# A change to a kernel

A Trainium2 kernel in raw Bass. Each change is traced through the code before it is run; then its result is given, and at the end why.

## The inputs

From the reference program:

~~~python
D_MODEL = 1024
BATCH = 1
SEQ = 512
DEPTH = 1
DEC_BATCH = 8
DEC_SEQ = 4
PAST_LEN = 256
PAGE_SIZE = 128
RET_HEADS = 4
RET_DK = 128
RET_DV = 128
RET_WIDTH = RET_HEADS * RET_DV
RET_CHUNK = 128
MOBA_HEADS = 8
MOBA_DH = 64
MOBA_WIDTH = MOBA_HEADS * MOBA_DH
MOBA_BLOCK = 256
MOBA_TOPK = 3
MOBA_QBLOCK = 128
N_GROUPS = 4
EXPERTS_PER_GROUP = 8
N_EXPERTS = N_GROUPS * EXPERTS_PER_GROUP
EXPERT_TOPK = 2
EXPERT_HIDDEN = 128
ALPHA = (2 * DEPTH) ** 0.25
BETA = (8 * DEPTH) ** -0.25
LN_EPS = 1e-5
W_IN = 4 * RET_WIDTH + 3 * MOBA_WIDTH + 2 * D_MODEL
kernel_name = "hybrid_retention_moba_hmoe_step"
F32 = jnp.float32
~~~

The reference program's inputs, by name, type and shape:

~~~text
x_prompt: float32 [1, 512, 1024]
x_sample: float32 [8, 4, 1024]
cache_k: float32 [1, 20, 128, 8, 64]
cache_v: float32 [1, 20, 128, 8, 64]
state_ret: float32 [1, 8, 4, 128, 128]
page_table: int32 [8, 2]
w_in: float32 [1, 1024, 5632]
b_merge: float32 [1, 2048]
gn_g: float32 [1, 512]
w_br_ret: float32 [1, 512, 1024]
w_br_moba: float32 [1, 512, 1024]
w_out: float32 [1, 1024, 1024]
ln1_g: float32 [1, 1024]
ln1_b: float32 [1, 1024]
w_router_group: float32 [1, 1024, 4]
b_router_group: float32 [1, 4]
w_router_expert: float32 [1, 4, 1024, 8]
b_router_expert: float32 [1, 4, 8]
w_exp_gate: float32 [1, 32, 1024, 128]
w_exp_up: float32 [1, 32, 1024, 128]
w_exp_down: float32 [1, 32, 128, 1024]
ln2_g: float32 [1, 1024]
ln2_b: float32 [1, 1024]
~~~

## The kernel

This version passes the check below. Parts that the changes do not touch are left out, as marked.

~~~python
from contextlib import ExitStack
import numpy as np
import concourse.bass as bass
from concourse import mybir
F32 = mybir.dt.float32
F32R = mybir.dt.float32r
I32 = mybir.dt.int32
U32 = mybir.dt.uint32
ALU = mybir.AluOpType
ACT = mybir.ActivationFunctionType
AX = mybir.AxisListType.X
P = 128
D = 1024
KD = D // P
NP, NS = 512, 32
T = NP + NS
HALF = T // 2
TT = NP // P + 1
SB, SL = 8, 4
# ... lines 20 to 23 left out
NE, NG, EPG = 32, 4, 8
CAP = 64
PAIRS = NE // 2
SLOTS = 12
OVT = (2 * T) // CAP + 1
OVP = (OVT + 1) // 2
COLS = PAIRS + OVP
EVEN = COLS + COLS % 2
EMPTY = 2048
ROW0 = 2 * NP + CAP + NS
# ... lines 34 to 41 left out
_CW = [("ident", P), ("dist", 512),
# ... lines 43 to 45 left out
       ("before", P), ("ones", P), ("iota", P), ("fold2", CAP), ("i4", NG), ("i8", EPG), ("e64", NE), ("tokid", 2 * TT), ("valid", TT), ("iv", OVT), ("eps", 1)]
# ... lines 47 to 52 left out
def constants():
# ... lines 54 to 61 left out
    put("iota", P, np.tile(p, (P, 1)))
# ... lines 63 to 65 left out
    ks = float(P) ** -0.5
# ... lines 67 to 79 left out
    s_of, h_of, q_of = p // NS, p % NS // SL, p % SL
    slope = np.array(SLOPES)[h_of]
    past = slope[:, None] * (np.arange(PAST)[None, :] - (PAST + q_of)[:, None])
    new = [np.where((j[None, :] // SL == 4 * g + s_of[:, None]) & (q_of[:, None] >= j[None, :] % SL),
# ... lines 84 to 86 left out
    put("fold", P, (s_of * SL + q_of)[:, None] == np.arange(4 * SL)[None, :])
    put("fold2", P, p[:, None] % CAP == np.arange(CAP)[None, :])
    put("i4", P, np.tile(np.arange(NG), (P, 1)))
    put("i8", P, np.tile(np.arange(EPG), (P, 1)))
    put("e64", P, np.tile(CAP * np.arange(NE), (P, 1)))
    tok = p[:, None] + P * np.arange(TT)[None, :]
    put("tokid", P, np.stack([np.where(tok < T, tok + c_ * T - EMPTY, 0) for c_ in range(2)], 1))
# ... lines 94 to 99 left out
        self.eng, self.sem, self.n = eng, sem, 0
# ... lines 101 to 108 left out
def hybrid_step(nc, xT_d, x_d, w_tiles, w_out_d, w_router, b_router, b_merge, gn_g, ln1_g, ln1_b, ln2_g, ln2_b,
# ... lines 110 to 112 left out
    with ExitStack() as ctx:
        def sb(name, shape, dt=F32):
            return ctx.enter_context(nc.sbuf_tensor(name, shape, dt))
        def sem(name):
            return ctx.enter_context(nc.semaphore(name))
# ... lines 118 to 137 left out
            return arena[0:rows, base:base + a * b].rearrange("p (a b) -> p a b", a=a)
        pt = tile3(OM, 2, 1280)
        tm = arena[:, TM:TM + 5 * 2560].rearrange("p (g t n) -> p g t n", g=5, t=TT)
        xT = tile3(XT, KD, T)
        fm = tile3(FM, 16, T)
        rk_t, rv_t, rg_t, mv_t = (tm[:, g] for g in (RK, RV, RG, MV))
        x_tm = tile3(0, TT, D)
        def expert(s):
            if s >= 8:
                return (cst[:, P:P + EW], scratch[:, 2048:2048 + EW],
                        w_ring[:, :, :].rearrange("p a n -> p (a n)")[:, 0:EW], arena[:, 0:EW])[s - 8]
            at = RING + (s + 5) % 8 * EW
            return arena[:, at:at + EW]
        xa_hi, xa_lo = under(0, [("xa_hi", [P, KD, T]), ("xa_lo", [P, KD, T])])
        oh_lo, oh_hi = under(0, [("slot_in_pair", [P, 2 * TT, P]), ("pair_of_slot", [P, 2 * TT, EVEN])])
        earlier, = under(6912, [("earlier", [P, 2 * P])])
        sel_t, = under(4096, [("selected", [P, TT, NE])])
        sel = sel_t[:]
        wo_late, m_hi = under(0, [("w_out_late", [P, 3, 2, D]), ("merged_hi", [P, 2, KD, P])])
        work = sb("work", [P, 2 * KD * T])
        def wo_part(k, lo):
            return wo_early[:, k, lo, :] if k < 5 else wo_late[:, k - 5, lo, :]
        def wo_raw(k):
            return arena[:, WO + (2 * k + 1) * D:WO + (2 * k + 2) * D] if k < 5 else work[:, (2 * k - 9) * D:(2 * k - 8) * D]
        merged = tile3(XT, KD, T)
        kv_s = tile3(XT, 4, 1024)
        rst = arena[:, XT + 4096:XT + 4352].rearrange("p (u v) -> p u v", u=2)
        xgT = work[:, 2048:4096].rearrange("p (u k t) -> p u k t", u=2, k=KD)
        yo = work[:, 4352:6400].rearrange("p (u n) -> p u n", u=2)
# ... lines 167 to 172 stand in the diff
        xg = [work[:, 0:1024], work[:, 1024:2048], w_ring[:, 3, :], work[:, 7168:8192]]
        w_hi2, w_lo2 = under(CO["cmask"][0], [("w_hi2", [P, D]), ("w_lo2", [P, D])])
        assert CO["cmask"][0] + 2 * D <= CO["sdecay"][0]
        cst = sb("cst", [P, NCONST])
        wr = sb("wr", [P, KD, NG + NE])
        br = sb("br", [P, NG + NE])
        bm = sb("bm", [P, 16])
        w_hi0, w_lo0 = under(3072, [("w_hi0", [P, D]), ("w_lo0", [P, D])])
        w_hi, w_lo = [w_hi0, w_hi1, w_hi2], [w_lo0, w_lo1, w_lo2]
        scratch = sb("scratch", [P, 5120])
        small = sb("small", [P, 2, 9])
        lg_m = scratch[:, 0:2560].rearrange("p (u n) -> p u n", u=2)
        sd = scratch[:, 2560:3584].rearrange("p (u n) -> p u n", u=2)
        past_st = cst[:, CO["room"][0]:CO["room"][0] + 6 * P].rearrange("p (u c v) -> p u c v", u=2, c=3)
        qbd = scratch[:, 3840:4864].rearrange("p (c q) -> p c q", c=4)
        qds = scratch[:, 4864:4992].rearrange("p (h q) -> p h q", h=RH)
        sds = scratch[:, 4992:5120].rearrange("p (h q) -> p h q", h=RH)
        st = tile3(TM, 16, P)
        om_s = arena[:, TM + 2048:TM + 2560]
        bt = w_ring[:, 2, :].rearrange("p (u n) -> p u n", u=2)
        vm = w_ring[:, 3, 0:512].rearrange("p (s v) -> p s v", s=4)
        qm = w_ring[:, 3, 512:1024].rearrange("p (s h q) -> p s h q", s=4, h=RH)
        spare = FM + 16 * T
        kd4, rv4, rg4, xs = (arena[:, spare + n * P:spare + (n + 1) * P] for n in range(4))
        pt_n = tile3(spare + 512, 3, P)
        oTs = tile3(spare + 896, 4, NS)
        lg_s = sb("lg_s", [P, NS + PAST])
        scaled_id = lg_s[:, 0:P]
        stack_s = lg_s[0:3 * NS, P:P + NS]
# ... lines 202 to 209 left out
        rtr = work[:, 4096:6400]
        logs = work[:, 6700:6700 + TT * 36].rearrange("p (t n) -> p t n", t=TT)
# ... lines 212 to 222 left out
        past_f, tok_f, sixty_f = (work[:, at:at + COLS] for at in (6656, 6688, 6720))
# ... lines 224 to 229 left out
        ps = ctx.enter_context(nc.psum_tensor("ps", [P, 8, 512], F32))
        def C(name, rows=P):
            o, w = CO[name]
            return cst[0:rows, o:o + w]
        ident = C("ident")
# ... lines 235 to 282 left out
        s_gsq = sem("group_std_ready")
        s_gn = sem("branch_rows_ready")
        s_ot = sem("branch_transposed")
        s_otc = sem("branch_copied")
        s_cgs = sem("gates_ready")
        s_cbu = sem("branches_used")
        s_mg = sem("merged_ready")
        s_wo = [sem(f"w_out_loaded{k}") for k in range(KD)]
        s_woh = sem("w_out_high_parts")
        s_wol = sem("w_out_low_parts")
        s_mh = sem("merged_high_parts")
        s_ml = sem("merged_low_parts")
        s_x = sem("x_rows_loaded")
        s_ln1 = sem("ln1_loaded")
        s_ln2 = sem("ln2_loaded")
        s_yh = sem("sample_y_half_done")
        s_xh = sem("sample_x1_half_ready")
        s_y = sem("y_done")
        s_yu = sem("y_used")
        s_var = sem("variance_ready")
        s_std = sem("std_ready")
        s_x1 = sem("x1_ready")
        s_x1s = sem("x1_stored")
        s_x1t = sem("x1_transposed")
        s_x1c = sem("x1_copied")
        s_lg = sem("router_logits_ready")
        s_gexp_i = sem("router_exp_in")
        s_gexp = sem("router_exp_done")
        s_tri = sem("rank_matrices_ready")
# ... lines 312 to 317 stand in the diff
        s_e = [sem(f"expert_gate_up_loaded{s}") for s in range(SLOTS)]
        s_ed = [sem(f"expert_down_loaded{s}") for s in range(SLOTS)]
        s_gx = [sem(f"tokens_gathered{u}") for u in range(4)]
        s_xt = sem("tokens_transposed")
        s_xc = sem("tokens_copied")
        s_gu = sem("gate_up_done")
        s_sl = sem("silu_done")
        s_h = sem("hidden_ready")
        s_ht = sem("hidden_transposed")
        s_hc = sem("hidden_copied")
        s_dn = sem("down_done")
        s_ye = sem("expert_rows_evacuated")
        s_ys = [sem(f"expert_rows_stored{u}") for u in range(2)]
        s_ovi = sem("overflow_index_ready")
        s_ovg = sem("overflow_gathered")
        s_ovw = sem("overflow_weights")
        s_ovs = sem("overflow_stored")
        s_ovd = sem("overflow_row_done")
        s_yl = sem("last_rows_evacuated")
        s_row = sem("slot_rows_ready")
        s_yg = [sem(f"rows_loaded{t}") for t in range(TT)]
        s_wt = sem("choice_weights_ready")
        s_wc = sem("choice_weights_stacked")
        s_dg = sem("weight_diagonals_ready")
        s_fz = sem("rows_summed")
        s_cen = sem("rows_centred")
        s_rs = sem("row_scales_ready")
        s_nrm = sem("rows_scaled")
        s_fin = sem("final_ready")
# ... lines 347 to 365 left out
        ORDER = ([("S", ("inner",))] + moba(0) + [("S", ("samp", 0))] + O("cross", 0) + inv(0) + skv(0)
                 + [("R", ("samp", 0))] + turned_head(0, 0) + ret(0) + turned_head(0, 1)
                 + moba(1) + O("pv", 0) + [("T", ("samp", 0))] + inv(1) + O("reto", 0) + O("sampv", 0) + ret(1)
                 + turned_head(1, 0) + O("reto", 1) + turned_head(1, 1) + O("sel", 0)
# ... lines 370 to 373 left out
                 + [("N", ("std",)), ("N", ("rows",)), ("V", (1,)), ("W", (1,))] + O("sel", 1) + [("G", (0,))]
# ... lines 375 to 417 left out
        def _(sp):
# ... lines 419 to 506 left out
                load_tile(m)
                if m == 12:
                    sp.wait_ge(s_otc, TT + 1)
                    sp.wait_ge(s_out, 32)
                if 12 <= m <= 20 and m % 2 == 0:
                    load_wo((m - 12) // 2)
            sp.wait_ge(s_tile, M_OF[("b", KD - 1)] + 1)
            for k in range(5, KD):
                load_wo(k)
            sp.wait_ge(s_tile, 3 * KD)
            sp.wait_ge(s_sto, 32)
            sp.dma_start(x_tm[:, 0:4, :], x_d[0:NP].rearrange("(t p) n -> p t n", p=P)).then_inc(s_x, 16)
            sp.dma_start(x_tm[0:NS, 4, :], x_d[NP:T]).then_inc(s_x, 16)
            sp.wait_ge(s_mg, 10)
            sp.dma_start(ln_g, ln1_g.partition_broadcast(P)).then_inc(s_ln1, 16)
            sp.dma_start(ln_b, ln1_b.partition_broadcast(P)).then_inc(s_ln1, 16)
            GU = 2 * D
            def load_parts(s, rows):
                sp.dma_start(expert(s)[:, 0:GU], rows[:, 0:GU]).then_inc(s_e[s], 16)
                sp.dma_start(expert(s)[:, GU:EW], rows[:, GU:EW]).then_inc(s_ed[s], 16)
            for s in range(3):
                load_parts(s, experts_d[s])
            for s in (10, 8, 9):
                load_parts(s, experts_d[s])
            for t in range(TT):
                if t == TT - 1:
                    sp.wait_ge(s_y, TT)
                    for s in range(3, 8):
                        load_parts(s, experts_d[s])
# ... lines 536 to 542 stand in the diff
            def next_experts(n):
                return [e + SLOTS for e in (2 * n, 2 * n + 1) if e + SLOTS < NE]
            def refill_down(n):
                sp.wait_ge(s_dn, n + 1)
                for e in next_experts(n):
                    sp.dma_start(expert(e % SLOTS)[:, GU:EW], experts_d[e][:, GU:EW]).then_inc(s_ed[e % SLOTS], 16)
            for n in range(11):
                sp.wait_ge(s_gu, n + 2)
                for e in next_experts(n):
                    sp.dma_start(expert(e % SLOTS)[:, 0:GU], experts_d[e][:, 0:GU]).then_inc(s_e[e % SLOTS], 16)
                if n > 0:
                    refill_down(n - 1)
            refill_down(10)
            sp.wait_ge(s_dn, 12)
            sp.dma_start(x_tm[:, 0:3], x1_d[0:3 * P].rearrange("(t p) n -> p t n", p=P)).then_inc(s_x, 16)
            sp.dma_start(ln_g, ln2_g.partition_broadcast(P)).then_inc(s_ln2, 16)
            sp.dma_start(ln_b, ln2_b.partition_broadcast(P)).then_inc(s_ln2, 16)
            sp.wait_ge(s_nov, 1)
            nov = sp.value_load(ev_i[0:1, 2 * OVP:2 * OVP + 1], min_val=0, max_val=OVP)
            with sp.If(nov > 0):
                with sp.Fori(0, nov) as i:
                    sp.wait_ge(s_dn, PAIRS + i)
                    for s in range(2):
                        e = sp.value_load(ev_i[0:1, bass.ds(2 * i + s, 1)], min_val=0, max_val=NE - 1)
                        sp.dma_start(expert(s), experts_d[bass.ds(e, 1)].rearrange("o p n -> (o p) n")
                                     ).then_inc(s_ovw, 16)
            for u in range(2):
                sp.wait_ge(s_ys[u], 16 * PAIRS // 2)
            sp.wait_ge(s_ovd, nov + 1)
            LAST = (4, 0, 1, 2, 3)
            for t in LAST:
                for g in range(2):
# ... lines 575 to 577 left out
                    else:
                        at = 2 * NP + g * CAP
                        sp.dma_start(x_tm[(g + 1) * NS:(g + 2) * NS, t, :], rows_d[at:at + NS]).then_inc(s_yg[t], 16)
            sp.wait_ge(s_fin, 1)
            sp.dma_start(y_sample.rearrange("b l n -> (b l) n"), x_tm[0:NS, 4, :]).then_inc(s_out, 16)
            for t in range(4):
# ... lines 584 to 587 left out
                sp.dma_start(y_prompt[0, t * P:(t + 1) * P, :], x_tm[:, t, :]).then_inc(s_out, 16)
# ... lines 589 to 594 left out
        def _(pe):
# ... lines 596 to 603 left out
            def project_split(b, bank, half, x_hi, x_lo, first=False):
                for k in range(KD):
                    if first and k % (KD // XQ) == 0:
# ... lines 607 to 612 left out
            def group(i, token_major):
                for j in range(4):
# ... lines 615 to 617 left out
                    project_split(j % 2, 2 * (j % 2), 0, xa_hi, xa_lo, first=j == 0 and token_major)
# ... lines 619 to 700 left out
            def products(jb):
# ... lines 702 to 750 left out
                else:
                    g = jb[1]
                    pe.wait_ge(s_ou, done("sampv", g))
                    for c in range(4):
                        m = mm(ps[:, b, c * 16:(c + 1) * 16], om_s[:, c * P:(c + 1) * P], C("fold"), start=True, stop=True)
# ... lines 756 to 768 left out
            def turn_rows(t):
# ... lines 770 to 774 left out
                else:
                    pe.wait_ge(s_ou, done("sel", 1))
# ... lines 777 to 833 left out
            def turn_x1(t):
                r = P if t < 4 else NS
                pe.wait_ge(*((s_x1, t + 1) if t < 4 else (s_xh, 1)))
                pe.wait_ge(s_x1c, t)
                for k in range(KD):
                    if t == 4 and k == 4:
                        pe.wait_ge(s_x1, t + 1)
                    m = tr(ps[:, 4 + k // 4, (k % 4) * P:(k % 4) * P + r], x_tm[0:r, t, k * P:(k + 1) * P], r)
                m.then_inc(s_x1t, 1)
            def router(t):
                r = P if t < 4 else NS
                pe.wait_ge(s_x1c, t + 1)
# ... lines 846 to 867 left out
                        mm(out, hi, wo_part(k, 1)[:, cols], start=False, stop=False)
                        m = mm(out, lo, wo_part(k, 0)[:, cols], start=False, stop=k == KD - 1)
                    if half == 0 and t > 1:
                        router(t - 2)
                m.then_inc(s_y, 1)
                if t == 1:
                    pe.wait_ge(s_cbu, 9)
                turn_x1(t - 1)
            router(TT - 2)
            turn_x1(TT - 1)
            router(TT - 1)
            pe.wait_ge(s_cbu, 9)
            def stay_active(n):
                for _ in range(n):
                    mm(ps[:, 3, 0:P], ident, ident, start=True, stop=True)
            stay_active(17)
            pe.wait_ge(s_msk, 1)
            pe.wait_ge(s_tri, 1)
            before, ones = earlier[:, 0:P], earlier[:, P:2 * P]
            rank_of = ps[:, 7, 0:(TT + 1) * NE].rearrange("p (t e) -> p t e", t=TT + 1)
            mm(rank_of[:, 0], before, sel[:, 0], start=True, stop=True)
            for s in range(TT):
                mm(rank_of[:, s + 1:TT + 1], ones, sel[:, s:s + 1].to_broadcast([P, TT - s, NE]),
                   start=s == 0, stop=False, skip_group_check=True)
            mm(rank_of[:, 1:TT], before, sel[:, 1:TT], start=False, stop=True, skip_group_check=True
               ).then_inc(s_pre, 1)
            pe.wait_ge(s_wt, 1)
            for g in range(2):
                for c in range(2):
                    mm(ps[c * CAP:(c + 1) * CAP, 5, g * TT:(g + 1) * TT], ident[:, g * CAP:(g + 1) * CAP], wts[:, c, :],
# ... lines 898 to 910 stand in the diff
                for k in range(KD):
                    m = tr(ps[:, k // 4, (k % 4) * P:(k % 4 + 1) * P], xg[u][:, k * P:(k + 1) * P], P)
                m.then_inc(s_xt, 1)
            def gate_up(slots, u, loaded):
                for s in range(2):
                    pe.wait_ge(*loaded(s))
                for k in range(KD):
                    for s in range(2):
                        m = mm(ps[s * CAP:(s + 1) * CAP, 2 + u, 0:2 * P], xgT[:, u, k, s * CAP:(s + 1) * CAP],
                               wgu(slots[s], k), start=k == 0, stop=k == KD - 1)
                m.then_inc(s_gu, 1)
            def turn_hidden(n, u):
                pe.wait_ge(s_h, n + 2)
                tr(ps[:, 2 + u, 2 * P:3 * P], hid[:, u], P).then_inc(s_ht, 1)
            def down(n, slots, u, loaded=True):
                pe.wait_ge(s_hc, n + 1)
                for s in range(2) if loaded else ():
                    pe.wait_ge(s_ed[slots[s]], 16 * ((2 * n + s) // SLOTS + 1))
                pe.wait_ge(s_ye, n + 1)
                for half in range(2):
                    for s in range(2):
# ... lines 932 to 945 stand in the diff
            down(PAIRS - 1, pair_slots(PAIRS - 1), 1)
            pe.wait_ge(s_nov, 1)
            nov = pe.value_load(ev_i[0:1, 2 * OVP:2 * OVP + 1], min_val=0, max_val=OVP)
            with pe.If(nov > 0):
                with pe.Fori(0, nov) as i:
                    pe.wait_ge(s_ovg, 16 * (i + 1))
                    pe.wait_ge(s_xc, PAIRS + 1 + i)
                    for k in range(KD):
                        m = tr(ps[:, k // 4, (k % 4) * P:(k % 4 + 1) * P], xg[0][:, k * P:(k + 1) * P], P)
                    m.then_inc(s_xt, 1)
                    pe.wait_ge(s_xc, PAIRS + 2 + i)
                    gate_up((0, 1), 0, lambda s: (s_ovw, 32 * (i + 1)))
                    turn_hidden(PAIRS + i, 0)
                    pe.wait_ge(s_ye, PAIRS + i + 2)
                    down(PAIRS + i, (0, 1), 0, loaded=False)
            pe.wait_ge(s_dg, 1)
            pe.wait_ge(s_yl, 1)
            pe.wait_ge(s_ye, PAIRS + nov + 2)
            pe.wait_ge(s_x, 48)
            def scaled_x1(t):
                for half in range(2):
                    mm(ps[:, 2 * t + half, :], scaled_id, x_tm[:, t, half * 512:(half + 1) * 512], start=True, stop=True,
                       skip_group_check=True)
            for t in range(3):
                scaled_x1(t)
            for _ in range(8):
                mm(ps[:, 7, 0:P], ident, ident, start=True, stop=True)
            for t in (4, 0, 1, 2, 3):
                if t == 2:
# ... lines 975 to 977 left out
                for half in range(2):
                    cols = slice(half * 512, (half + 1) * 512)
                    if t == 4:
                        m = mm(ps[0:NS, 6 + half, :], stack_s, x_tm[0:3 * NS, t, cols], start=True, stop=True)
                        continue
                    for g in range(2):
                        m = mm(ps[g * CAP:(g + 1) * CAP, 2 * t + half, :], dg[:, g, t], picked[:, t, g, cols],
# ... lines 985 to 987 left out
        def _(act):
# ... lines 989 to 1023 left out
            def biases(p):
# ... lines 1025 to 1028 left out
                for u in range(2):
                    m = A(bt[:, u], C("dist"), ACT.Identity, scale=SLOPES[2 * p + u])
# ... lines 1031 to 1072 left out
            for kind, jb in ORDER:
# ... lines 1074 to 1082 left out
                elif kind == "O" and jb == ("sel", 1):
                    act.wait_ge(s_ou, done("sel", 1))
                    act.wait_ge(s_qs, 1)
                    A(o_r[:, M_HI:M_HI + 4, NP:T], oTs, ACT.Identity).then_inc(s_otc, 1)
                elif (kind, jb) == ("N", ("std",)):
                    act.wait_ge(s_gst, 1)
                    A(gstd[:], gmv[:, :, 1], ACT.Sqrt, bias=C("eps")).then_inc(s_gsq, 1)
# ... lines 1090 to 1107 left out
            def merged_high(t, k0=0, k1=KD):
# ... lines 1109 to 1111 left out
                A(m_hi[:, t % 2, k0:k1, 0:r], merged[:, k0:k1, t * P:t * P + r], ACT.Identity).then_inc(s_mh, 1)
# ... lines 1113 to 1126 left out
            def std(n, r):
                act.wait_ge(s_var, n + 1)
                A(lsd[0:r, n:n + 1], lmv[0:r, n % 2, 1:2], ACT.Sqrt, bias=C("eps", r)).then_inc(s_std, 1)
            for t in range(TT):
# ... lines 1131 to 1139 left out
                m.then_inc(s_x1c, 1)
# ... lines 1141 to 1145 left out
            def copy_tokens(n, u):
                act.wait_ge(s_xt, n + 1)
# ... lines 1148 to 1166 left out
            act.wait_ge(s_dn, PAIRS)
            act.wait_ge(s_ys[1], 16 * (PAIRS // 2 - 1))
# ... lines 1169 to 1171 left out
            with act.If(nov > 0):
                with act.Fori(0, nov) as i:
                    copy_tokens(PAIRS + 1 + i, 0)
                    silu(PAIRS + i, 0)
                    copy_hidden(PAIRS + i, 0)
            for i, t in enumerate((4, 0, 1, 2, 3)):
                r = P if t < 4 else NS
                std(TT + i, r)
                if t != 3:
                    act.wait_ge(s_cen, i + 1)
                    act.wait_ge(s_rs, i + 1)
                    A(x_tm[0:r, t, :], x_tm[0:r, t, :], ACT.Identity, scale=lsd[0:r, TT + i:TT + i + 1]).then_inc(s_nrm, 1)
        @block.gpsimd
        def _(pool):
# ... lines 1186 to 1198 left out
            for h in range(RH):
                k = rk_t[:, 0:4, h * P:(h + 1) * P]
                pv.tensor_tensor(k, k, C("kdec").rearrange("p (h t) -> p h t", h=RH)[:, h, :].unsqueeze(2)
                                 .to_broadcast([P, 4, P]), ALU.mult)
                m = pv.tensor_scalar(rk_t[0:NS, 4, h * P:(h + 1) * P], rk_t[0:NS, 4, h * P:(h + 1) * P],
                                     C("kdec_s", NS)[:, h:h + 1], None, ALU.mult)
# ... lines 1205 to 1207 left out
            pv.tensor_tensor(rg_t[:, 0:4, :], rg_t[:, 0:4, :], gng.unsqueeze(1).to_broadcast([P, 4, G]), ALU.mult)
# ... lines 1209 to 1211 left out
            ch.link(pv.tensor_tensor(qds, fm[:, 4 * FM_OF[RQ]:4 * FM_OF[RQ] + 4, NP:T],
                                     C("qdec_s").rearrange("p (h q) -> p h q", h=RH), ALU.mult))
            for c in range(4):
                m = pv.tensor_tensor(qbd[:, c].rearrange("p (s h q) -> p s h q", s=SB, h=MH),
                                     fm[:, 4 * FM_OF[MQ] + c, NP:T].rearrange("p (s q) -> p s q", s=SB)
                                     .unsqueeze(2).to_broadcast([P, SB, MH, SL]),
                                     C("headmask").rearrange("p (c h) -> p c h", c=4)[:, c].unsqueeze(1).unsqueeze(3)
                                     .to_broadcast([P, SB, MH, SL]), ALU.mult)
            m.then_inc(s_qs, 1)
            def mask_samples(g):
                bcol = C("bcol").rearrange("p (b q) -> p b q", b=SB)
                for s in range(4):
                    m = pv.tensor_tensor(qm[:, s], qds, bcol[:, 4 * g + s:4 * g + s + 1, :].to_broadcast([P, RH, NS]),
                                         ALU.mult)
                m.then_inc(s_qm, 1)
                pv.tensor_tensor(vm, rv4.unsqueeze(1).to_broadcast([P, 4, P]),
                                 C("brow")[:, 4 * g:4 * g + 4].unsqueeze(2).to_broadcast([P, 4, P]), ALU.mult
                                 ).then_inc(s_vm, 1)
            pool.wait_ge(s_sp, 28)
            pool.wait_ge(s_mv, 16 * 12)
            mask_samples(0)
            pool.wait_ge(s_o, done("cross", 0))
            pool.wait_ge(s_s, used(("skv", 0, 3)))
            mask_samples(1)
            pool.wait_ge(s_x1s, 16 * TT)
            pool.wait_ge(s_idx, 1)
            def gather(dst, at, done):
                pv.indirect_dma_start(dst, None, x1_d, bass.IndirectOffsetOnAxis(at.bitcast(U32), 0),
                                      bounds_check=T - 1, oob_is_err=False).then_inc(done, 16)
            def scatter(at, src, done):
                pv.indirect_dma_start(rows_d, bass.IndirectOffsetOnAxis(at.bitcast(U32), 0), src, None,
                                      bounds_check=ROWS - 1, oob_is_err=False).then_inc(done, 16)
            def send_rows(n):
                pool.wait_ge(s_ye, n + 3)
# ... lines 1246 to 1253 stand in the diff
                    pool.wait_ge(s_row, 1)
                if n >= 6:
                    send_rows(n - 6)
            for n in range(PAIRS - 5, PAIRS):
                send_rows(n)
            pool.wait_ge(s_nov, 1)
            nov = pool.value_load(ev_i[0:1, 2 * OVP:2 * OVP + 1], min_val=0, max_val=OVP)
            with pool.If(nov > 0):
                with pool.Fori(0, nov) as i:
                    pool.wait_ge(s_xt, PAIRS + 1 + i)
                    pool.wait_ge(s_ovi, i + 1)
                    pool.wait_ge(s_idle, 2 * i + 1)
                    pool.wait_ge(s_ovd, i + 1)
                    pv.tensor_tensor(idle[:], C("eps"), C("eps"), ALU.add).then_inc(s_idle, 1)
                    gather(xg[0], idx_o[:], s_ovg)
                    pool.wait_ge(s_ye, PAIRS + i + 3)
                    pool.wait_ge(s_idle, 2 * i + 2)
                    pv.tensor_tensor(idle[:], C("eps"), C("eps"), ALU.add).then_inc(s_idle, 1)
                    scatter(row_o[:], yo[:, 0], s_ovs)
                    pool.wait_ge(s_ovs, 16 * (i + 1))
                    pool.wait_ge(s_idle, 2 * i + 3)
                    pv.tensor_tensor(idle[:], C("eps"), C("eps"), ALU.add).then_inc(s_ovd, 1)
            for i, t in enumerate((4, 0, 1, 2)):
                r = P if t < 4 else NS
                pool.wait_ge(s_nrm, i + 1)
                pv.tensor_tensor(x_tm[0:r, t, :], x_tm[0:r, t, :], ln_b[0:r], ALU.add).then_inc(s_fin, 1)
        @block.vector
        def _(dve):
            v = nc.vector
# ... lines 1283 to 1288 left out
            def split_weights(b, j, loaded, split_before, done):
# ... lines 1290 to 1292 left out
                v.tensor_tensor(w_lo[b][:], w_ring[:, j, :], w_hi[b][:].bitcast(F32), ALU.subtract).then_inc(done, 1)
            split_weights(0, 0, 16, 0, s_sp)
            for q in range(XQ):
# ... lines 1296 to 1298 left out
                v.tensor_tensor(xa_lo[:, k, :], xT[:, k, :], xa_hi[:, k, :].bitcast(F32), ALU.subtract
# ... lines 1300 to 1311 left out
            for n in range(20, 26):
                dve.wait_ge(s_proj, n + 1)
                split_weights(n % 2, (n + 2) % 4, 16 * ((n + 2) // 4 + 1), n + 2, s_sp)
                if n < 24:
# ... lines 1316 to 1319 left out
                    q, decay = fm[:, 4 * FM_OF[RQ] + h, :], C("qdec")[:, h * HALF:(h + 1) * HALF]
# ... lines 1321 to 1326 left out
            def scores(jb):
                bank = s_bank(jb)
                dve.wait_ge(s_s, used(jb))
                if jb[0] == "inner":
                    m = v.tensor_tensor(sds[0:NS], ps[0:NS, bank, 0:RH * NS].rearrange("p (h q) -> p h q", h=RH),
                                        C("sdecay", NS).rearrange("p (h q) -> p h q", h=RH), ALU.mult)
                elif jb[0] == "moba":
# ... lines 1334 to 1338 left out
                    m = v.tensor_tensor_reduce(logit(u, qb), ps[:, bank, 0:w], bt[:, u, 512 - w:512], -1.0, BIG,
                                               ALU.add, ALU.min, nmax[:, at:at + 1])
                elif jb[0] == "samp":
# ... lines 1342 to 1344 left out
                    m = v.tensor_tensor_reduce(lg_s[:], ps[:, bank, 0:NS + PAST], C("sbias")[:, NS * g:NS * g + NS + PAST],
                                               -1.0, BIG, ALU.add, ALU.min, nmax_s)
                elif jb[0] == "ret":
# ... lines 1348 to 1350 left out
                    m = v.tensor_tensor(sd[:, h % 2].rearrange("p (c n) -> p c n", c=4),
                                        ps[:, bank, :].rearrange("p (c n) -> p c n", c=4),
                                        C("cmask").rearrange("p (h n) -> p h n", h=RH)[:, h:h + 1, :]
                                        .to_broadcast([P, 4, P]), ALU.mult)
                else:
# ... lines 1356 to 1358 left out
                    m = v.scalar_tensor_tensor(s_, s_, float(GAMMAS[h] ** SL),
                                               ps[:, bank, :].rearrange("p (b v) -> p b v", b=4), ALU.mult, ALU.add)
# ... lines 1361 to 1372 left out
            def products(jb):
                bank = o_bank(jb)
                dve.wait_ge(s_o, O_IDX[jb] + 1)
                if jb[0] == "pv":
                    p = jb[1]
                    dve.wait_ge(s_ohm, p + 1)
                    m = v.tensor_tensor(o_r[:, M_LO + p, 0:NP], ps[:, bank, :], o_r[:, M_HI + p, 0:NP].bitcast(F32),
                                        ALU.subtract)
# ... lines 1381 to 1385 left out
                elif jb[0] == "rets":
# ... lines 1387 to 1392 left out
                    for c in range(1, 4):
                        m = v.scalar_tensor_tensor(state[:, c] if c < 3 else rst[:, h % 2], state[:, c - 1],
                                                   float(GAMMAS[h] ** P), ps[:, bank, c * P:(c + 1) * P],
                                                   ALU.mult, ALU.add)
                        if c < 3:
                            ch.link(m)
                elif jb[0] == "cross":
                    if jb[1] == 0:
                        m = v.tensor_copy(xs, ps[:, bank, 0:P])
                    else:
                        m = v.tensor_tensor(xs, xs, ps[:, bank, 0:P], ALU.add)
                elif jb[0] == "sampv":
                    if jb[1] > 0:
                        dve.wait_ge(s_o, done("sel", 0))
                    m = v.scalar_tensor_tensor(om_s.rearrange("p (h d) -> p h d", h=MH),
                                               ps[:, bank, :].rearrange("p (h d) -> p h d", h=MH), ssum_s,
                                               C("own").unsqueeze(2).to_broadcast([P, MH, DH]), ALU.mult, ALU.mult)
# ... lines 1410 to 1423 left out
            def norm_rows():
# ... lines 1425 to 1430 left out
                for h in range(RH):
                    o, n = rk_t[:, 3, h * P:(h + 1) * P], 4 * h + 3
                    m = v.tensor_scalar(o, o, gstd[:, n:n + 1], gmv[:, n, 0:1], ALU.mult, ALU.add)
# ... lines 1434 to 1439 left out
                ch.link(v.tensor_scalar(xs, xs, gmv[:, n, 0:1], gstd[:, n:n + 1], ALU.subtract, ALU.mult))
                v.tensor_tensor(xs, xs, rg4, ALU.mult).then_inc(s_gn, 1)
            def split_tile(m):
                if m < 2:
                    dve.wait_ge(s_hi, 28 + m + 1)
                    v.tensor_tensor(w_lo[w_buf(m)][:], w_ring[:, m % 4, :], w_hi[w_buf(m)][:].bitcast(F32), ALU.subtract
# ... lines 1446 to 1452 left out
            def turned_rows(t):
# ... lines 1454 to 1456 left out
                v.tensor_tensor(o_r[:, R_LO:R_LO + 4, cols], ps[:, x_bank(t), 0:4 * r].rearrange("p (c n) -> p c n", c=4),
                                o_r[:, R_HI:R_HI + 4, cols].bitcast(F32), ALU.subtract).then_inc(s_olo, 1)
# ... lines 1459 to 1473 left out
            v.tensor_tensor(o_r[:, M_LO:M_LO + 4, NP:T], oTs, o_r[:, M_HI:M_HI + 4, NP:T].bitcast(F32), ALU.subtract
                            ).then_inc(s_olo, 1)
            def merge(n):
# ... lines 1477 to 1485 left out
                v.tensor_tensor(mg, mg, tb, ALU.add).then_inc(s_mg, 1)
            def wo_low(k):
                dve.wait_ge(s_woh, k + 1)
                v.tensor_tensor(wo_part(k, 1), wo_raw(k), wo_part(k, 0).bitcast(F32), ALU.subtract).then_inc(s_wol, 1)
            def merged_low(t, n, k0=0, k1=KD):
                cols = slice(t * P, t * P + (P if t < 4 else NS))
                dve.wait_ge(s_mh, n)
                low = m_lo[:, k0:k1, cols] if t < 4 else m_hi[:, t % 2, :, NS:2 * NS]
                v.tensor_tensor(low, merged[:, k0:k1, cols],
                                m_hi[:, t % 2, k0:k1, 0:P if t < 4 else NS].bitcast(F32), ALU.subtract).then_inc(s_ml, 1)
# ... lines 1496 to 1518 left out
            for t in range(TT):
                r = P if t < 4 else NS
                z = x_tm[0:r, t, :]
                for q in range(2):
# ... lines 1523 to 1527 left out
                    m = v.scalar_tensor_tensor(z[:, cols], z[:, cols], ALPHA, ps[0:r, 2 * (t % 2) + q, :], ALU.mult, ALU.add)
                    if t == 4:
                        ch.link(m)
                        m = v.tensor_tensor(z[:, cols], z[:, cols], ps[NS:2 * NS, 2 * (t % 2) + q, :], ALU.add)
# ... lines 1532 to 1545 left out
                ch.link(v.scalar_tensor_tensor(z, z, lmv[0:r, t % 2, 0:1], ln_g[0:r], ALU.subtract, ALU.mult))
                inverse_std(t, r)
                if t == 4:
                    v.scalar_tensor_tensor(z[:, 0:512], z[:, 0:512], lsd[0:r, t:t + 1], ln_b[0:r, 0:512], ALU.mult, ALU.add
                                           ).then_inc(s_xh, 1)
                    v.scalar_tensor_tensor(z[:, 512:D], z[:, 512:D], lsd[0:r, t:t + 1], ln_b[0:r, 512:D], ALU.mult, ALU.add
                                           ).then_inc(s_x1, 1)
                else:
                    v.scalar_tensor_tensor(z, z, lsd[0:r, t:t + 1], ln_b[0:r], ALU.mult, ALU.add).then_inc(s_x1, 1)
            L = ch.link
            tt_, ts_, tr_ = v.tensor_tensor, v.tensor_scalar, v.tensor_reduce
            def tmp(o, *shape):
                n = int(np.prod(shape))
                a = rtr[:, o:o + n]
                if len(shape) == 2:
                    a = a.rearrange("p (a b) -> p a b", a=shape[0])
                elif len(shape) == 3:
                    a = a.rearrange("p (a b c) -> p a b c", a=shape[0], b=shape[1])
                return a
            s1, s2 = tmp(160, TT, NG, EPG), tmp(320, TT, NG, EPG)
            es4 = tmp(480, TT, NG, EPG)
            pos, ge = tmp(640, TT, NE), tmp(800, TT, NE)
            e5 = [tmp(960 + 40 * k, TT, EPG) for k in range(5)]
            g5 = [tmp(1160 + 20 * k, TT, NG) for k in range(4)]
            f5 = [tmp(1300 + 5 * k, TT) for k in range(12)]
            c32 = [tmp(1400 + 32 * k, NE) for k in range(5)]
            ev = tmp(1600, OVT, NE)
            evs = tmp(2250, 54)
            v.memset(tmp(1400, NE), 1.0)
# ... lines 1575 to 1578 left out
            tt_(logs[:, 0:4], lp[:, 0:4], br[:].unsqueeze(1).to_broadcast([P, 4, 36]), ALU.add)
            L(tt_(logs[0:NS, 4], lp[0:NS, 4], br[0:NS], ALU.add))
            def bc(a, n):
                return a.unsqueeze(2).to_broadcast([P, TT, n])
            def first_max(src, ramp, n, peak, eq, low, onehot):
                L(tr_(peak, src, AX, ALU.max))
                L(tt_(eq, src, bc(peak, n), ALU.is_ge))
                L(v.scalar_tensor_tensor(eq, eq, -64.0, C(ramp).unsqueeze(1).to_broadcast([P, TT, n]),
                                         ALU.mult, ALU.add))
                L(tr_(low, eq, AX, ALU.min))
                L(tt_(onehot, eq, bc(low, n), ALU.is_equal))
            gl = logs[:, :, 0:NG]
            el = logs[:, :, NG:NG + NE].rearrange("p t (g e) -> p t g e", g=NG)
            gmax, m1, m2, low, gsum, w1 = f5[0:6]
            first_max(gl, "i4", NG, gmax, g5[0], low, g5[1])
            tt_(dgl, gl, bc(gmax, NG), ALU.subtract).then_inc(s_gexp_i, 1)
            L(tt_(g5[2], g5[1], bc(C("valid"), NG), ALU.mult))
            L(tt_(es4, el, g5[1].unsqueeze(3).to_broadcast([P, TT, NG, EPG]), ALU.mult))
            es, es2, oh1, oh2, eq8 = e5
            L(tr_(es, es4.rearrange("p t g e -> p t e g"), AX, ALU.add))
            first_max(es, "i8", EPG, m1, eq8, low, oh1)
            L(v.scalar_tensor_tensor(es2, oh1, -BIG, es, ALU.mult, ALU.add))
            first_max(es2, "i8", EPG, m2, eq8, low, oh2)
            tt_(dm, m2, m1, ALU.subtract).then_inc(s_gexp_i, 1)
            for s_, oh in ((s1, oh1), (s2, oh2)):
                m = tt_(s_, oh.unsqueeze(2).to_broadcast([P, TT, NG, EPG]),
                        g5[2].unsqueeze(3).to_broadcast([P, TT, NG, EPG]), ALU.mult)
            L(m)
            flat = "p t g e -> p t (g e)"
            tt_(sel, s1.rearrange(flat), s2.rearrange(flat), ALU.add).then_inc(s_msk, 1)
            dve.wait_ge(s_gexp, 1)
            L(tr_(gsum, dgl, AX, ALU.add))
            dve.wait_ge(s_gexp, 2)
            L(ts_(w1, dm, 1.0, None, ALU.add))
            L(tt_(w1, w1, gsum, ALU.mult))
            L(v.reciprocal(wts[:, 0, :], w1))
# ... lines 1615 to 1622 stand in the diff
            L(tt_(over, tot.unsqueeze(2).to_broadcast([P, NE, more]),
                  C("e64")[:, 1:more + 1].unsqueeze(1).to_broadcast([P, NE, more]), ALU.is_gt))
            L(tr_(nov_, over, AX, ALU.add))
            tt_(pos, rank, C("e64").unsqueeze(1).to_broadcast(b32), ALU.add)
            L(v.tensor_tensor_scan(incl, one, nov_, 0.0, ALU.mult, ALU.add))
            L(v.scalar_tensor_tensor(off, incl, float(NE - 1), nov_, ALU.add, ALU.subtract))
            L(v.scalar_tensor_tensor(off, off, float(CAP), C("e64"), ALU.mult, ALU.subtract))
            L(v.scalar_tensor_tensor(ge, rank, float(CAP), off.unsqueeze(1).to_broadcast(b32), ALU.is_ge, ALU.mult))
            L(tt_(pos, pos, ge, ALU.add))
            both = tmp(160, 2, TT * NE)
            at = tmp(1600, 2, TT * NE)
            slf = tmp(1300, 2 * TT)
            L(tt_(at, pos.rearrange("p t e -> p (t e)").unsqueeze(1).to_broadcast([P, 2, TT * NE]), both, ALU.mult))
            L(tr_(slf, at.rearrange("p c (t e) -> p (c t) e", t=TT), AX, ALU.add))
            L(v.tensor_copy(slot_i[:].rearrange("p c t -> p (c t)"), slf))
            lo_i, hi_i = lohi[:, 0], lohi[:, 1]
            ts_(lo_i, slot_i[:], P - 1, None, ALU.bitwise_and)
            L(ts_(hi_i, slot_i[:], 7, None, ALU.logical_shift_right))
            lof, hif = tmp(2230, 2, TT), tmp(2240, 2, TT)
            eq_hi = work[:, 2048:2048 + 2 * TT * EVEN].rearrange("p (n q) -> p n q", n=2 * TT)
            v.tensor_copy(lof, lo_i)
            L(v.tensor_copy(hif, hi_i))
            for c in range(2):
                o = slice(c * TT, (c + 1) * TT)
                v.tensor_tensor(oh_lo[:, o], C("iota").unsqueeze(1).to_broadcast([P, TT, P]),
                                lof[:, c].unsqueeze(2).to_broadcast([P, TT, P]), ALU.is_equal)
                L(v.tensor_tensor(eq_hi[:, o], C("iota")[:, 0:EVEN].unsqueeze(1).to_broadcast([P, TT, EVEN]),
                                  hif[:, c].unsqueeze(2).to_broadcast([P, TT, EVEN]), ALU.is_equal))
                v.tensor_tensor(oh_hi[:, o], eq_hi[:, o],
                                C("tokid")[:, c * TT:(c + 1) * TT].unsqueeze(2).to_broadcast([P, TT, EVEN]),
# ... lines 1653 to 1655 left out
            ts_(row_f[:], held, float(EMPTY), None, ALU.add)
            L(ts_(past_f, held, float(T - EMPTY), float(T), ALU.is_ge, ALU.mult))
            L(tt_(tok_f, row_f[:], past_f, ALU.subtract))
            L(v.tensor_copy(idx_i[:], tok_f))
            ts_(idx_i[0:1], tok_f[0:1], float(T - 1), None, ALU.min).then_inc(s_idx, 1)
            ts_(past_f, held, float(T - EMPTY), float(CAP), ALU.is_ge, ALU.mult)
# ... lines 1662 to 1664 left out
            L(v.scalar_tensor_tensor(row_f[:], sixty_f, float(CAP), tok_f, ALU.mult, ALU.add))
            L(tt_(row_f[:], row_f[:], past_f, ALU.add))
            L(v.scalar_tensor_tensor(row_f[0:1], C("iota", 1)[:, 0:COLS], float(ROW0), row_f[0:1], ALU.add, ALU.min))
            v.tensor_copy(row_i[:], row_f[:]).then_inc(s_row, 1)
            i1 = incl[0:1]
            L(tt_(ev[0:1], i1.unsqueeze(1).to_broadcast([1, OVT, NE]),
                  C("iv", 1).unsqueeze(2).to_broadcast([1, OVT, NE]), ALU.is_le))
            L(tr_(evs[0:1, 0:OVT], ev[0:1], AX, ALU.add))
            L(v.memset(ev_i[:], 0))
            L(ts_(ev_i[0:1, 0:OVT], evs[0:1, 0:OVT], float(NE - 1), None, ALU.min))
            L(ts_(evs[0:1, 32:32 + OVP], C("iota", 1)[:, 0:OVP], 2.0, incl[0:1, NE - 1:NE], ALU.mult, ALU.is_lt))
            L(tr_(evs[0:1, 50:51], evs[0:1, 32:32 + OVP], AX, ALU.add))
# ... lines 1677 to 1684 left out
            tt_(dg, C("fold2").unsqueeze(1).unsqueeze(2).to_broadcast([P, 2, 4, CAP]),
                wcol[:, 0:2 * TT].rearrange("p (g t) -> p g t", g=2)[:, :, 0:4].unsqueeze(3).to_broadcast([P, 2, 4, CAP]),
# ... lines 1687 to 1709 left out
            expert_rows(PAIRS - 1, 1, lambda: dve.wait_ge(s_ys[1], 16 * (PAIRS // 2 - 1)), halves=1)
            dve.wait_ge(s_nov, 1)
            nov = dve.value_load(ev_i[0:1, 2 * OVP:2 * OVP + 1], min_val=0, max_val=OVP)
            with dve.If(nov > 0):
                with dve.Fori(0, nov) as i:
                    dve.wait_ge(s_ovd, i + 1)
                    v.tensor_copy(row_o[:], row_i[:, bass.ds(PAIRS + i, 1)])
                    v.tensor_copy(idx_o[:], idx_i[:, bass.ds(PAIRS + i, 1)]).then_inc(s_ovi, 1)
                    hidden(PAIRS + i, 0)
                    def free():
                        dve.wait_ge(s_ys[0], 16 * PAIRS // 2)
                        dve.wait_ge(s_ovd, i + 1)
                    expert_rows(PAIRS + i, 0, free)
# ... lines 1723 to 1730 left out
            def centre(i, t):
# ... lines 1732 to 1734 left out
                for q in range(2):
                    cols = slice(q * 512, (q + 1) * 512)
                    m = v.scalar_tensor_tensor(x_tm[0:r, t, cols], ps[0:r, b + q, :], lmv[0:r, n % 2, 0:1],
                                               ln_g[0:r, cols], ALU.subtract, ALU.mult)
# ... lines 1739 to 1747 left out
            z = x_tm[:, 3, :]
            v.scalar_tensor_tensor(z, z, lsd[:, 2 * TT - 1:2 * TT], ln_b, ALU.mult, ALU.add).then_inc(s_cen, 1)
def kernel(x_prompt, x_sample, cache_k, cache_v, state_ret, page_table, w_in, b_merge, gn_g, w_br_ret, w_br_moba,
# ... lines 1751 to 1763 left out
    first = tiles(np.concatenate(order, 1))
# ... lines 1765 to 1772 left out
    arrays = {
        "xT": c(x.T.reshape(KD, P, T).transpose(1, 0, 2)),
        "x": c(x),
        "w_tiles": c(np.concatenate([first, both], 0)),
# ... lines 1777 to 1801 left out
~~~

## The check

Each version is built for the chip and then run in the instruction-level simulator with its race detector on. The run must end, and the outputs must be finite and agree with the reference within bounds. A version can fail by a data race, a semaphore race, a deadlock, NaN or inf, wrong values, a read of memory that it has not written, or a refusal by the build. The simulator fills memory that was never written with NaN and refuses most reads of bytes that still belong to an earlier tile.

## Change 1, to the kernel above

~~~diff
--- before.py
+++ after.py
@@ -167,6 +167,7 @@
         sg = work[:, 6400:6656].rearrange("p (u n) -> p u n", u=2)
         hid = work[:, 6656:6912].rearrange("p (u n) -> p u n", u=2)
         hidT = work[:, 6912:7168].rearrange("p (u n) -> p u n", u=2)
+        oh_first = work[:, 3072:3072 + TT * P].rearrange("p (t c) -> p t c", t=TT)
         picked = arena[:, RING:RING + 8 * D].rearrange("p (t g n) -> p t g n", t=4, g=2)
         dg = work[:, 8192:8704].rearrange("p (g t n) -> p g t n", g=2, t=4)
         w_ring = sb("w_ring", [P, 4, D])
@@ -312,6 +313,7 @@
         s_msk = sem("selection_ready")
         s_pre = sem("ranks_ready")
         s_oh = sem("slot_onehots_ready")
+        s_of = sem("first_pair_onehots_ready")
         s_ohu = sem("slot_onehots_used")
         s_idx = sem("slot_tokens_ready")
         s_nov = sem("overflow_count_ready")
@@ -536,7 +538,7 @@
                 sp.wait_ge(s_x1, t + 1)
                 rows = P if t < 4 else NS
                 sp.dma_start(x1_d[t * P:t * P + rows], x_tm[0:rows, t, :]).then_inc(s_x1s, 16)
-            sp.wait_ge(s_gx[0], 16)
+            sp.wait_ge(s_xt, 1)
             sp.wait_ge(s_x1t, TT)
             sp.wait_ge(s_x1s, 16 * TT)
             load_parts(11, experts_d[11])
@@ -898,13 +900,21 @@
                        start=True, stop=True, skip_group_check=True)
             mm(ps[NS:2 * NS, 5, 2 * TT:2 * TT + 1], ident[:, 0:NS], wts[:, 0, TT - 1:TT], start=True, stop=True,
                skip_group_check=True).then_inc(s_wc, 1)
-            stay_active(17)
+            def gather_first(k0, k1):
+                for k in range(k0, k1):
+                    for t in range(TT):
+                        r = P if t < 4 else NS
+                        m = mm(ps[:, k // 4, (k % 4) * P:(k % 4 + 1) * P], x_tm[0:r, t, k * P:(k + 1) * P],
+                               oh_first[0:r, t, :], start=t == 0, stop=t == TT - 1)
+                return m
+            pe.wait_ge(s_of, 1)
+            gather_first(0, 5)
             for n in range(2 * TT):
                 if n % TT == 0:
                     pe.wait_ge(s_oh, n // TT + 1)
                 m = mm(ps[:, 6, 256:256 + EVEN], oh_lo[:, n], oh_hi[:, n], start=n == 0, stop=n == 2 * TT - 1)
             m.then_inc(s_ohu, 1)
-            stay_active(15)
+            gather_first(5, KD).then_inc(s_xt, 1)
             def turn_tokens(n, u, par):
                 pe.wait_ge(s_gx[u], par)
                 pe.wait_ge(s_xc, n)
@@ -932,14 +942,11 @@
                         m = mm(ps[s * CAP:(s + 1) * CAP, 4 + 2 * u + half, :], hidT[:, u, s * CAP:(s + 1) * CAP],
                                wd(slots[s], half), start=True, stop=True)
                 m.then_inc(s_dn, 1)
-            pe.wait_ge(s_x1c, TT)
-            pe.wait_ge(s_idx, 1)
-            turn_tokens(0, 0, 16)
             for n in range(PAIRS):
                 u = n % 2
                 pe.wait_ge(s_xc, n + 1)
                 gate_up(pair_slots(n), u, lambda s: (s_e[pair_slots(n)[s]], 16 * ((2 * n + s) // SLOTS + 1)))
-                turn_tokens(n + 1, (n + 1) % 4, 16 * ((n + 1) // 4 + 1))
+                turn_tokens(n + 1, (n + 1) % 4, 16 * ((n + 1 + 3) // 4))
                 if n > 0:
                     down(n - 1, pair_slots(n - 1), 1 - u)
                 turn_hidden(n, u)
@@ -1246,8 +1253,8 @@
                 if n == PAIRS - 1:
                     pool.wait_ge(s_yl, 1)
                 scatter(row_i[:, n:n + 1], yo[:, n % 2], s_ys[n % 2])
-            for n in range(PAIRS + 1):
-                if n >= 4:
+            for n in range(1, PAIRS + 1):
+                if n >= 5:
                     pool.wait_ge(s_xt, n - 3)
                 gather(xg[n % 4], idx_i[:, n:n + 1], s_gx[n % 4])
                 if n == 5:
@@ -1615,8 +1622,16 @@
             tt_(wts[:, 1, :], wts[:, 0, :], dm, ALU.mult).then_inc(s_wt, 1)
             dve.wait_ge(s_pre, 1)
             one, nov_, incl, off, low_ = c32
+            first = tmp(2260, TT, 2)
             rank = ps[:, 7, 0:TT * NE].rearrange("p (t e) -> p t e", t=TT)
             tot = ps[:, 7, TT * NE:(TT + 1) * NE]
+            L(v.scalar_tensor_tensor(first, sel[:, :, 0:2], float(EMPTY), rank[:, :, 0:2], ALU.mult, ALU.add))
+            for e in range(2):
+                m = v.scalar_tensor_tensor(oh_first[:, :, e * CAP:(e + 1) * CAP],
+                                           first[:, :, e:e + 1].to_broadcast([P, TT, CAP]), float(EMPTY),
+                                           C("iota")[:, 0:CAP].unsqueeze(1).to_broadcast([P, TT, CAP]),
+                                           ALU.subtract, ALU.is_equal)
+            m.then_inc(s_of, 1)
             more = T // CAP
             over = tmp(1600, NE, more)
             b32 = [P, TT, NE]
~~~

### Trace

1. Hunks in order:
 - `oh_first` names `work[:, 3072:3712]` (5 × 128 words).
 - Semaphore `s_of` is new.
 - SP's wait before `load_parts(11, ...)` goes from `s_gx[0]` 16 to `s_xt` 1.
 - PE: `gather_first` replaces two `stay_active` runs, reads `x_tm` and `oh_first`, writes banks 0 and 1, and increments `s_xt`.
 - PE: `turn_tokens(0, 0, 16)` and its `s_x1c`, `s_idx` waits go; the `s_gx` threshold becomes `16 * ((n + 1 + 3) // 4)`.
 - Pool: gathers start at n=1, and the `s_xt` wait starts at n=5.
 - DVE: `first` in `tmp(2260, TT, 2)`, then two writes of `oh_first`, then `s_of`.

2. Is `oh_first` clear of live data? `xgT` is `work[:, 2048:4096]`, so `xgT[:, 1]` is 3072 to 4096 and overlaps it. `eq_hi` takes 2·5·26 = 260 words, 2048 to 2308, no overlap. `sel` starts at 4096. The late output weights lay there earlier, but DVE writes after `dve.wait_ge(s_pre, 1)`, which PE raises after all output products. `xgT[:, 1]` is first written by the copy of pair 1, after `s_xt` reaches 2; that follows every `gather_first` on PE, whose matmuls complete in program order, as the Trainium skill's tensor engine page states. Both reuses are ordered.

3. Does `first` destroy something? It covers rtr words 2260 to 2270. `lof` and `hif` end at 2250; `evs` is 2250 to 2304 and is written later on DVE, behind many linked instructions. No printed value is live there.

4. Is `sel` visible to the first new instruction? It was written with `.then_inc(s_msk, 1)`; PE waits for `s_msk`, and DVE then waits for `s_pre`. The chain carries completion, so no link is missing. `first` is linked before its two readers. Only the second `oh_first` write increments `s_of`. The skill calls the Vector queue strict FIFO, and the two writes touch different columns, so the later completion stands for both.

5. Values. Selected token: first = 2048 + rank, and minus 2048 gives rank, matched with iota 0..63. Unselected: rank − 2048 is at most −1504, no match. Rank 64 or more matches nothing, which is the overflow case. The later code uses `pos = rank + e64`, so expert 0 rank r is slot r and expert 1 rank r is slot 64 + r: column `e*CAP + r` agrees. All sums are exact in fp32. Tile 4 uses rows 0:32 on both operands, so stale rows of `x_tm` are not read.

6. Layout. `lhsT` is `x_tm[0:r, t, k*P:(k+1)*P]` (r × 128), `rhs` is r × 128; the output is feature by slot, which is what the transposes of `xg` placed in the same `ps[:, k // 4, ...]`. Each k is a complete group from t=0 to t=4 before the next starts, so a `start` clearing the bank's bits disturbs no open group. Empty slots become zero, which is finite.

7. Are banks 0 and 1 free? Their last readers are DVE's tile 4 layer-norm reads; `turn_x1(TT - 1)` waits for `s_x1` 5, later than those reads. Meanwhile DVE reads banks 7 and 6, which differ. ACT's copy starts at `s_xt` 1, and `turn_tokens(1)` waits for `s_xc` 1 before writing the banks again.

8. What went with the removed waits? `router(TT - 1)` already waits for `s_x1c` 5. Without `s_idx`, `gate_up(0)` may run early, into bank 2, which no printed instruction reads at that time. ACT's `xgT[:, 0]` copy overlays `eq_hi`; DVE's `eq_hi` reads feed `oh_hi`, PE waits for `s_oh` 2 before the second `gather_first` part, and only that part raises `s_xt`. The increment line for `s_oh` is left out. `down(1)` writes banks 6 and 7; before it `turn_tokens(1)` needs `s_gx[1]`, which follows `s_idx`. DVE's later read of `held` precedes its own `hidden` work, on whose `s_h` count PE waits. `silu(0)` may write 6400:6656 sooner; no printed DVE operand lies there.

9. Does expert 11 overwrite `x_tm` too soon? `arena[:, 0:EW]`, with EW = 3072, covers `x_tm` tiles 0 to 2. The wait is now `s_xt` 1, raised by the last matmul of `gather_first(5, KD)`, and `s_x1s` 80 covers the stores. Tiles 3 and 4 stay. That reuse closes.

10. Counts. Gathers 1, 2, 3 give `s_gx` 1..3 = 16; n=4 gives `s_gx[0]` = 16. PE: turn 1 needs 16·(4//4) = 16; turn 4, 16·(7//4) = 16; turn 5, 16·2 = 32; turn 16, 16·(19//4) = 64, after gathers 4, 8, 12, 16. Pool at n=5 needs `s_xt` 2, which is turn 1, last reader of `xg[1]`. At n=4 no wait remains: `xg[0]` is `work[:, 0:1024]`, which holds `oh_lo`; PE's reads end at `s_ohu`, DVE reads `held` after it and raises `s_idx`, on which Pool waits before any gather. The bytes a skipped index leaves there are old one-hots, finite. Final `s_xt` is 1 + 16 = 17, matching `PAIRS + 1 + i` in the overflow loop.

11. Can a cycle form? PE waits for `s_of` after `s_wc`; DVE raises `s_of` after `s_pre`, already issued by PE. DVE then makes `s_oh`, PE gives `s_ohu`, DVE gives `s_idx`, Pool gathers. SP's wait for `s_xt` 1 needs no expert 11 data. No loop.

12. Legality: `scalar_tensor_tensor` takes one PSUM tensor (`rank`) with SBUF `sel`, and the second form takes two SBUF inputs on the same start partition; the skill allows one PSUM tensor input. `sel` may be typed float32r, since other split values are read through `.bitcast(F32)` and this read is not. The declaration of `under` is left out; no printed line makes that read illegal, and the values 0 and 1 are exact.

13. Weighing: the riskiest new access is the expert 11 load over `x_tm` tiles 0 to 2, closed by `sp.wait_ge(s_xt, 1)`; next is gather 4 over `oh_lo`, closed by Pool's `s_idx` wait. The remaining doubt is the dtype of `sel`. The forecast is that the version passes.

Verdict before the run: it passes the check (chance of passing: 82 in 100).

### Result

The version passed the check.

## Why change 1 passed

A near version failed with a data race:

~~~text
RaceCondition: Single-core race (core 0)
WRITE(work) without proper synchronization with prior op READ(work) which is PE instruction #3316, but this WRITE is only synchronized with PE instructions through #3305. The current op is SDMA packets on SWDGE queue 0 (qPoolDynamic) engines 0,1,2,3,4,5,6,7,8,9,10,11,12,13,14,15 (#2 on engine 0).
Prior Instruction I-3504 :  PE Matmult out=[dt.float32@ps_set+896:[[4096, 128], [1, 128]]] in=[dt.float32@work_set+7168:[[8704, 128], [1, 128]], dt.float32@arena_set+896:[[29696, 128], [1, 128]]] start_tensor_calc=True stop_tensor_calc=False tile_size=(128, 128) tile_position=(0, 0) 
[cut]
~~~

From that version to this one:

~~~diff
--- before.py
+++ after.py
@@ -168,5 +168,5 @@
         hid = work[:, 6656:6912].rearrange("p (u n) -> p u n", u=2)
         hidT = work[:, 6912:7168].rearrange("p (u n) -> p u n", u=2)
-        oh_first = work[:, 7168:7168 + TT * P].rearrange("p (t c) -> p t c", t=TT)
+        oh_first = work[:, 3072:3072 + TT * P].rearrange("p (t c) -> p t c", t=TT)
         picked = arena[:, RING:RING + 8 * D].rearrange("p (t g n) -> p t g n", t=4, g=2)
         dg = work[:, 8192:8704].rearrange("p (g t n) -> p g t n", g=2, t=4)
~~~

The easiest place to break was the home of `oh_first`. PE still reads it in `gather_first(5, KD)`, issued after the increment of `s_ohu`, while Pool may already be gathering. Pool's entry waits, `s_x1s` and `s_idx`, cover PE likely only up to that increment (the wait on `s_ohu` is in left-out lines), and gathers 1 to 4 have no `s_xt` wait.

In the near version `oh_first` was `work[:, 7168:7168 + TT * P]`, inside `xg[3]`, `work[:, 7168:8192]`. The matmul named writes `ps` offset 896, bank 1 column 384, and reads `arena` 896 and `work` 7168: k=7, t=0. Synchronization reached #3305 and the reader is #3316, eleven later; k=7, t=0 is the eleventh matmul of `gather_first(5, KD)`. So #3305 is likely the one that raises `s_ohu`, and the write is likely gather 3.

At 3072 to 3712 the buffer misses every `xg` slot in `work` and lies in `xgT[:, 1]`. `act.wait_ge(s_xt, n + 1)` with n=1 needs 2, whereas the last `gather_first` matmul raises it to 1. The rule, that an overwrite needs an ordering after the last read, comes from the message. The pass settles nothing about the chip.

The trace in hindsight. Step 2 decided it: it set 3072 to 3712 against `xgT[:, 1]` and closed the reuse with `s_xt` 2. Step 2 never compares the range with the four `xg` buffers, the clash the near version had, and step 13 ranks two other accesses as riskiest, so the sharpest risk was closed only through the chosen address. The recounts hold: `s_gx` 16, 16, 32, 64 and a final `s_xt` of 17. Step 8 rests on left-out lines for `s_oh` and `held`, step 10 for the `s_ohu` wait, step 9 for EW, and steps 2 and 10 for the base of `under`. The pass settles step 12's doubt: the build accepts the read of `sel`.

To carry over. When a new buffer is laid over shared scratch, compare its range with every DMA target there, and check that the wait before that DMA covers the buffer's last read, including reads issued after the semaphore it rests on.
